# A change to a kernel

A Trainium2 kernel in raw Bass. Each change is traced through the code before it is run; then its result is given, and at the end why.

## The inputs

From the reference program:

~~~python
D_MODEL = 1024
BATCH = 1
SEQ = 512
DEPTH = 1
D_G = D_MODEL // 4
N_GROUPS = 5
D_MIX = N_GROUPS * D_G
N_SUB = 4
HEAD_DIM = D_G // N_SUB
CONV_A = 3
CONV_D = 31
CHUNK = 128
POOL_WINDOWS = (2, 4, 8, 16)
MEM_LEN = 256
LN_EPS = 1e-5
DEEPNORM_ALPHA = (2.0 * DEPTH) ** 0.25
DEEPNORM_BETA = (8.0 * DEPTH) ** -0.25
SPLIT_SIZES = (D_G, D_G, D_G, D_G, D_G, D_G, D_G, D_G, D_G, D_MIX)
D_IN = sum(SPLIT_SIZES)
SPLIT_OFFSETS = tuple(int(o) for o in np.cumsum(SPLIT_SIZES)[:-1])
DEPTH_2 = 2
N_MIXERS = 2
N_MLSTM = (DEPTH_2 + 1) // 2
N_HGRN = DEPTH_2 // 2
CHUNK_2 = 64
M_HEADS = 8
M_DV = D_MODEL // M_HEADS
M_DQK = M_DV // 2
M_QK = M_HEADS * M_DQK
M_V = M_HEADS * M_DV
M_PROJ = 2 * M_QK + 2 * M_V + 2 * M_HEADS
CONV_K = 4
IGATE_CAP = 15.0
HG_EXPAND = 128
HG_HEADS = D_MODEL // HG_EXPAND
HG_DK = HG_EXPAND
HG_DV = D_MODEL // HG_HEADS
HG_PROJ = 2 * HG_HEADS * HG_DK + 2 * D_MODEL
D_FF = 2816
N_EXPERTS = 8
TOP_K = 2
D_FF_EXPERT = D_FF // 2
EPS = 1e-6
NEG = -1e30
def setup_inputs(seed=0):
    out = dict(first_inputs(seed))
    for name, value in second_inputs(seed + 1).items():
        if name != "x":
            out[name + "_2"] = value
    return out
def setup_inputs(seed=0):
    import zlib
    import numpy as np
    out = dict(_drawn_inputs(seed))
    spreads = {}
    factors = {'mem': 3.363,
     'sg_ln_g': 8.0,
     'sg_ln_b': 8.0,
     'sg_b': 4.582,
     'pool_scale': 3.612,
     'cc_dw_b': 8.0,
     'cc_ln_g': 6.406,
     'cc_ln_b': 6.761,
     'w_kv': 3.581,
     'norm1_w_2': 5.624,
     'norm2_w_2': 3.582,
     'final_norm_w_2': 8.894,
     'm_i_bias_2': 8.0,
     'm_conv_b_2': 55.938,
     'm_norm_w_2': 8.0,
     'h_norm_w_2': 8.0}
    for name, (base, spread) in spreads.items():
        noise = np.random.default_rng([zlib.crc32(name.encode()), seed]).standard_normal(out[name].shape)
        drawn = base * np.exp(spread * noise) if base else spread * noise
        out[name] = __import__('jax').numpy.asarray(drawn.astype(out[name].dtype))
    for name, factor in factors.items():
        out[name] = (out[name] * factor).astype(out[name].dtype)
    return out
~~~

## The kernel

This version passes the check below. Parts that the changes do not touch are left out, as marked.

~~~python
from contextlib import ExitStack
import concourse.bass as bass
from concourse import mybir
F32 = mybir.dt.float32
U32 = mybir.dt.uint32
ALU = mybir.AluOpType
ACT = mybir.ActivationFunctionType
AX = mybir.AxisListType.X
P = 128
S = 512
ST = S // P
D = 1024
KD = D // P
DG = 256
MEM = 256
TAPS_A, TAPS_D, TAPS_M = 3, 31, 4
HEADS = 8
FF = 2816
FFE = FF // 2
KF = FF // P
KE = FFE // P
EXPERTS = 8
ALPHA = 2.0 ** 0.25
SLOTS = 8
SLOT = 11 * P
BANKS = 4
BIG = 1e30
# ... lines 28 to 36 stand in the diff
          ("lb", 8), ("h_norm", 8), ("mi_b", 1), ("mf_b", 1)]
CONSTS = [("ident", P), ("tri", P), ("neg", P), ("restart", S), ("pinv", 32), ("pwin", 2), ("eps5", 1),
          ("eps6", 1), ("iota", EXPERTS), ("one", 1), ("before", P), ("first_row", EXPERTS), ("tok_id", ST)]
STREAM = [("kv", 4, KD), ("in", 28, KD), ("out", 8, 10), ("m_in", 24, KD), ("m_out", 8, KD),
          ("ffn_up", 2 * KF, KD), ("ffn_down", 16, KE), ("h_in", 32, KD), ("h_out", 8, KD)]
def columns(table):
    at, out = 0, {}
    for name, n in table:
        out[name] = (at, at + n)
        at += n
    return out, at
PCOL, NPAR = columns(PARAMS)
CCOL, NCST = columns(CONSTS)
class Link:
    def __init__(self, sem):
        self.sem, self.n = sem, 0
    def on(self, eng):
        def step(ins):
            self.n += 1
            ins.then_inc(self.sem, 1)
            eng.wait_ge(self.sem, self.n)
            return ins
        return step
class Stream:
    def __init__(self):
        self.uses, self.last, self.done = [0] * SLOTS, [0] * SLOTS, 0
    def place(self, n, kt, dram):
        plan = Plan()
        plan.n, plan.kt, plan.dram = n, kt, dram
        plan.done = self.done
        plan.uses = list(self.uses)
        plan.free = list(self.last)
        for b in range(n):
            self.uses[b % SLOTS] += 1
            self.last[b % SLOTS] = self.done + b + 1
        self.done += n
# ... lines 73 to 75 left out
def rows(i, n):
    return slice(i * n, (i + 1) * n)
class Chip:
    def __init__(self, nc, ctx):
        self.nc, self.ctx = nc, ctx
        sb = self.sb
        self.X = sb("x_res", [P, KD, S])
        self.HN = sb("x_norm", [P, KD, S])
        self.A = sb("act", [P, 32, S])
        self.W = sb("work", [P, 18, S])
        self.ring = sb("ring", [P, SLOTS, SLOT])
        self.par = sb("par", [P, NPAR])
        self.cst = sb("cst", [P, NCST])
        self.ones128 = sb("ones128", [P, P])
        self.ones256 = sb("ones256", [P, P])
        self.ones1024 = sb("ones1024", [P, P])
        self.ones = sb("ones", [P, P])
        self.lvl = sb("lvl", [P, 8, P], U32)
        self.sel = sb("sel", [HEADS, HEADS, P])
        self.sgw = sb("sgw", [P, 4, P])
        self.sgb = sb("sgb", [P, 2, P])
        self.plw = sb("plw", [P, 2, P])
        self.pw = sb("pw", [P, 2, DG])
        self.gw = sb("gw", [P, KD, 16])
        self.rw = sb("rw", [P, KD, EXPERTS])
# ... lines 101 to 108 stand in the diff
        self.d_rows = dram("normed_rows", (S, D))
        self.d_result = dram("expert_rows", (PASSES * ROWS, D))
        self.ps = ctx.enter_context(nc.psum_tensor("banks", [P, 8, S], F32))
        self.loaded = [self.sem(f"slot{s}_loaded") for s in range(SLOTS)]
        self.blocks_done = self.sem("blocks_done")
        self.evac = self.sem("blocks_out")
        self.vlink, self.alink, self.glink, self.plink = (Link(self.sem(n)) for n in
                                                          ("dve_step", "act_step", "pool_step", "pe_step"))
        self.norm_in, self.norm_mean, self.norm_cent, self.norm_sq, self.norm_var, self.norm_std = (
            self.sem(n) for n in ("norm_in", "norm_mean", "norm_centred", "norm_squared", "norm_var", "norm_std"))
        self.norms = self.means = self.waited = 0
        self.stored = self.sem("stored")
    def sb(self, name, shape, dt=F32):
        return self.ctx.enter_context(self.nc.sbuf_tensor("sb_" + name, shape, dt))
    def sem(self, name):
        return self.ctx.enter_context(self.nc.semaphore(name))
# ... lines 125 to 127 left out
    def c(self, name):
        a, b = CCOL[name]
        return self.cst[:, a:b]
def load_first(m, sp, plan):
    w = plan.kt * P
    for s in range(min(SLOTS, plan.n)):
        if plan.free[s]:
            sp.wait_ge(m.blocks_done, plan.free[s])
        sp.dma_start(m.ring[:, s, 0:w], plan.dram[s]).then_inc(m.loaded[s], 16)
def load_rest(m, sp, plan):
    w = plan.kt * P
    def load(b, s):
        sp.wait_ge(m.blocks_done, b + (plan.done + 1 - SLOTS))
        sp.dma_start(m.ring[:, s, 0:w], plan.dram[b]).then_inc(m.loaded[s], 16)
    turns = plan.n // SLOTS
    if turns > 1:
        with sp.Fori(1, turns) as i:
            for s in range(SLOTS):
                load(i * SLOTS + s, s)
    for b in range(max(turns, 1) * SLOTS, plan.n):
        load(b, b % SLOTS)
def product(m, pe, plan, block, loop=True, after=None):
    def one(b, s, use):
        pe.wait_ge(m.loaded[s], use * 16 + 16 * (plan.uses[s] + 1))
        out = b + (plan.done + 1 - BANKS)
        if not isinstance(out, int) or out > 0:
            pe.wait_ge(m.evac, out)
        block(m.ps[:, s % BANKS, :], m.ring[:, s, :]).then_inc(m.blocks_done, 1)
# ... lines 156 to 179 left out
class Norm:
    def __init__(self, m, v, ones, sq, std, eps, centred, waits=True, bank=4):
# ... lines 182 to 185 left out
        self.v, self.ones, self.sq, self.std, self.eps, self.bank = v, ones, sq, std, eps, bank
        self.n = v.shape[1]
    def pe(self, m, pe):
        bank, nt = m.ps[:, self.bank, :], self.n
# ... lines 190 to 196 left out
        bank = m.ps[:, self.bank + 1, :]
# ... lines 198 to 209 left out
    def root(self, m, act):
        act.wait_ge(m.norm_var, self.k)
        m.nc.scalar.activation(self.std, m.ps[:, self.bank + 1, :], ACT.Sqrt, bias=self.eps).then_inc(m.norm_std, 1)
    def dve(self, m, dve):
        if self.mean_k:
            dve.wait_ge(m.norm_mean, self.mean_k)
            mean = m.ps[:, self.bank, :].unsqueeze(1).broadcast_to([P, self.n, S])
            m.nc.vector.tensor_tensor(self.v, self.v, mean, ALU.subtract).then_inc(m.norm_cent, 1)
        dve.wait_ge(m.norm_std, self.k)
        m.vlink.on(dve)(m.nc.vector.reciprocal(self.std, self.std))
    def spread(self, n=None):
        return self.std.unsqueeze(1).broadcast_to([P, n or self.n, S])
def give(eng, ins, sem, count):
    ins.then_inc(sem, 1)
    eng.wait_ge(sem, count)
DA, DGT, XC, XA, BA, CA, V, U, Q, GATE = 0, 2, 4, 6, 8, 10, 12, 14, 16, 18
YA, YB, YC, YD, YE = 0, 2, 4, 6, 8
def stage_setup(m, a):
    nc = m.nc
    m.s_small, m.s_x, m.s_mem, m.s_gel, m.s_const = (m.sem(n) for n in ("small_loaded", "x_loaded", "mem_loaded",
                                                                        "table_loaded", "consts_set"))
    m.s_zero = m.sem("table_cleared")
    m.memT = m.W[:, 14:18, :].rearrange("p a (b c) -> p (a b) c", c=MEM)
    with nc.Block() as block:
        @block.sync
        def _(sp):
            sp.dma_start(m.memT, a["memT"]).then_inc(m.s_mem, 16)
            load_first(m, sp, m.plans["kv"])
            sp.dma_start(m.X[:], a["xT"]).then_inc(m.s_x, 16)
        @block.scalar
        def _(act):
# ... lines 241 to 248 left out
                              a["sgb"][h].partition_broadcast(64)).then_inc(m.s_small, 16)
            m.n_small = 16 * 16
            act.wait_ge(m.s_small, m.n_small)
            nc.scalar.activation(m.cond[:], m.p("c"), ACT.Silu).then_inc(m.alink.sem, 1)
            m.alink.n += 1
            act.wait_ge(m.alink.sem, m.alink.n)
        @block.vector
        def _(dve):
            step = m.vlink.on(dve)
            for t, v in ((m.ones128, 1 / P), (m.ones256, 1 / DG), (m.ones1024, 1 / D), (m.ones, 1.0)):
                step(nc.vector.memset(t[:], v))
        @block.gpsimd
        def _(pool):
# ... lines 262 to 267 stand in the diff
def stage_project(m):
    nc, A, W = m.nc, m.A, m.W
    chunk = [W[:, 2 + 2 * i:4 + 2 * i, :].rearrange("p a c -> p (a c)") for i in range(CHUNKS)]
    sums = [m.HN[:, 2 * i:2 * i + 2, :].rearrange("p a c -> p (a c)") for i in range(2)]
    chunk_in, chunk_used = [m.sem(f"cond_loaded{i}") for i in range(CHUNKS)], m.sem("cond_used")
    acc_ready, acc_done = m.sem("cond_summed"), m.sem("cond_out")
    kv, inn, out = m.plans["kv"], m.plans["in"], m.plans["out"]
    m.kT, m.vm = A[:, 28, :].rearrange("p (j c) -> p j c", c=MEM), A[:, 29, :].rearrange("p (t c) -> p t c", c=DG)
    m.conv = W[:, 10:12, :]
    with nc.Block() as block:
        @block.sync
        def _(sp):
            load_first(m, sp, inn)
            load_rest(m, sp, inn)
            load_first(m, sp, out)
        @block.tensor
        def _(pe):
            pe.wait_ge(m.s_mem, 16)
            keys, values = by_features(m, m.memT, KD), by_tokens(m, m.memT, KD, 2)
            turn = iter((keys, keys, values, values))
            product(m, pe, kv, lambda bank, w: next(turn)(bank, w))
# ... lines 289 to 298 left out
            product(m, pe, inn, by_features(m, m.X, KD), loop=False, after=spread_sums)
        @block.gpsimd
        def _(pool):
            for n in range(2 * 6 * KD * D // COND):
# ... lines 303 to 306 left out
        def _(act):
            step = m.alink.on(act)
            for b in range(4):
                act.wait_ge(m.blocks_done, kv.done + b + 1)
                if b < 2:
                    nc.scalar.activation(m.kT[:, b, :], m.ps[:, b, 0:MEM], ACT.Copy).then_inc(m.evac, 1)
                else:
                    nc.scalar.activation(m.vm[:, :, rows(b - 2, P)],
                                         m.ps[:, b, 0:2 * P].rearrange("p (t c) -> p t c", c=P),
                                         ACT.Copy).then_inc(m.evac, 1)
            for b in range(inn.n):
                act.wait_ge(m.blocks_done, inn.done + b + 1)
                how = (ACT.Sigmoid if DGT <= b < XC else ACT.Gelu_apprx_tanh if V <= b < Q else
                       ACT.Silu if b >= GATE else ACT.Copy)
                nc.scalar.activation(A[:, b, :], m.ps[:, b % BANKS, :], how).then_inc(m.evac, 1)
        @block.vector
        def _(dve):
            step = m.vlink.on(dve)
            ready = lambda tile: dve.wait_ge(m.evac, inn.done + tile)
# ... lines 326 to 388 left out
            for layer in range(2):
                for half, w in ((0, "norm1"), (1, "norm2")):
                    at = layer * 48 + half * 24 + 8
# ... lines 392 to 394 left out
def stage_mix(m):
    nc, A, W, ps = m.nc, m.A, m.W, m.ps
# ... lines 397 to 405 left out
    (vn_ready, vt_ready, vt_out, mixed, mixed_used, conv_ready, conv_act, pw_done, pool_done, score, score_top, probs,
     probs_scaled, pt_ready, pt_out, pv_done, masked, y_out) = (m.sem("mix_" + n) for n in (
# ... lines 408 to 410 left out
    with nc.Block() as block:
# ... lines 412 to 417 left out
        def _(pe):
# ... lines 419 to 443 left out
            for h in range(4):
# ... lines 445 to 455 left out
                        last = nc.tensor.transpose(ps[:, 4 + k, rows(t, P)], prob[:, t, rows(k, P)], m.c("ident"))
                last.then_inc(pt_ready, 1)
                pe.wait_ge(pt_out, h + 1)
                if h == 0:
                    pe.wait_ge(y_out, 1)
# ... lines 461 to 531 left out
    nc, step = m.nc, m.vlink.on(dve)
# ... lines 533 to 536 left out
def stage_out(m):
# ... lines 538 to 540 left out
    with nc.Block() as block:
# ... lines 542 to 550 left out
        def _(dve):
            for b in range(plan.n):
                dve.wait_ge(m.blocks_done, plan.done + b + 1)
                nc.vector.scalar_tensor_tensor(m.X[:, b, :], m.X[:, b, :], ALPHA, m.ps[:, b % BANKS, :], ALU.mult,
                                               ALU.add).then_inc(m.evac, 1)
            dve.wait_ge(m.evac, plan.done + plan.n)
# ... lines 557 to 579 left out
def stage_m_project(m):
    nc, A, W, ps = m.nc, m.A, m.W, m.ps
# ... lines 582 to 585 left out
    gates, gate_in, gate_soft, f_ready, em_in, conv_in, c_ready, cT_ready = (m.sem("m_" + n) for n in (
        "gates", "gate_rows", "gate_funcs", "forget", "floor_in", "conv_in", "decay", "decay_turned"))
    with nc.Block() as block:
# ... lines 589 to 593 left out
        def _(pe):
# ... lines 595 to 600 left out
            turn = iter([parts[0]] * 8 + [parts[1]] * 8 + [parts[0]] * 8)
# ... lines 602 to 608 left out
        def _(act):
# ... lines 610 to 614 left out
            for b in range(plan.n):
                act.wait_ge(m.blocks_done, plan.done + b + 1)
                how = ACT.Sigmoid if b >= 16 else ACT.Copy
                nc.scalar.activation(A[:, b, :], ps[:, b % BANKS, :], how).then_inc(m.evac, 1)
# ... lines 619 to 628 left out
        def _(dve):
# ... lines 630 to 646 left out
            for b in range(8):
                dve.wait_ge(m.evac, plan.done + b + 1)
# ... lines 649 to 660 left out
def stage_m_heads(m):
    nc, A, W, ps, g = m.nc, m.A, m.W, m.ps, m.g
    prob, dens, sq = W[:, 0:4, :], (W[:, 4, :], W[:, 11, :]), W[:, 5:6, :]
    dec = W[:, 6:10, :]
    spread, edge, decay, score, prob_ready, counted, summed = (m.sem("mh_" + n) for n in (
# ... lines 666 to 668 left out
    def totals(pe, h):
# ... lines 670 to 672 left out
        for bank in (6, 5):
# ... lines 674 to 676 left out
            last.then_inc(counted if bank == 6 else summed, 1)
# ... lines 678 to 748 left out
def stage_residual(m, name, act_in, kt, gate, nxt, halves=1):
    nc, plan = m.nc, m.plans[name]
    with nc.Block() as block:
# ... lines 752 to 757 left out
        def _(pe):
            parts = [by_features(m, act_in[:, h * kt:(h + 1) * kt, :], kt) for h in range(halves)]
            turn = iter(parts * plan.n)
            product(m, pe, plan, lambda bank, w: next(turn)(bank, w))
        @block.vector
        def _(dve):
            step = m.vlink.on(dve)
            for b in range(plan.n):
                dve.wait_ge(m.blocks_done, plan.done + b + 1)
                x = m.X[:, b // halves, :]
                nc.vector.scalar_tensor_tensor(x, m.ps[:, b % BANKS, :], gate(b // halves), x, ALU.mult,
                                               ALU.add).then_inc(m.evac, 1)
                if halves > 1:
                    dve.wait_ge(m.evac, plan.done + b + 1)
def stage_ffn(m):
    nc, A, W, ps = m.nc, m.A, m.W, m.ps
    plan = m.plans["ffn_up"]
    silu, = (m.sem("ffn_silu"),)
    pairs = SLOTS // 2
    with nc.Block() as block:
# ... lines 778 to 784 left out
        turns, rest = divmod(plan.n // 2, pairs)
        @block.scalar
        def _(act):
            def one(j, s):
                act.wait_ge(m.blocks_done, j * 2 + (plan.done + 1))
                out = j * 2 + (plan.done - 2)
                act.wait_ge(m.evac, out)
                nc.scalar.activation(W[:, s % 2, :], ps[:, 2 * s % BANKS, :], ACT.Silu).then_inc(silu, 1)
# ... lines 793 to 798 left out
        def _(dve):
            def one(j, s):
                dve.wait_ge(silu, j + 1)
                dve.wait_ge(m.blocks_done, j * 2 + (plan.done + 2))
                out = A[:, bass.ds(j, 1), :] if not isinstance(j, int) else A[:, j:j + 1, :]
                nc.vector.tensor_tensor(out, W[:, s % 2:s % 2 + 1, :], ps[:, (2 * s + 1) % BANKS:(2 * s + 1) % BANKS + 1, :],
                                        ALU.mult).then_inc(m.evac, 2)
# ... lines 806 to 814 left out
def stage_h_project(m):
    nc, A, W, ps = m.nc, m.A, m.W, m.ps
    plan = m.plans["h_in"]
    lb, oml, ex = m.small[:, 16:24], m.small[:, 24:32], m.small[:, 32:40]
    lb_in, lb_exp, both, log_in, log_out = (m.sem("h_" + n) for n in ("lb_in", "lb_exp", "sigmoids", "log_in", "logs"))
    with nc.Block() as block:
# ... lines 821 to 825 left out
        def _(pe):
            parts = by_features(m, m.HN, KD), by_tokens(m, m.HN, KD, ST)
            turn = iter([parts[0]] * 16 + [parts[1]] * 8 + [parts[0]] * 8)
            product(m, pe, plan, lambda bank, w: next(turn)(bank, w), loop=False)
        @block.scalar
        def _(act):
# ... lines 832 to 834 left out
            for b in range(plan.n):
                act.wait_ge(m.blocks_done, plan.done + b + 1)
                bank = ps[:, b % BANKS, :]
                if 8 <= b < 16:
                    nc.scalar.activation(W[:, b - 8, :], bank, ACT.Sigmoid, scale=-1.0).then_inc(both, 1)
                    nc.scalar.activation(A[:, b, :], bank, ACT.Sigmoid).then_inc(m.evac, 1)
                else:
                    nc.scalar.activation(A[:, b, :], bank, ACT.Copy if 16 <= b < 24 else ACT.Silu).then_inc(m.evac, 1)
# ... lines 843 to 848 left out
        def _(dve):
# ... lines 850 to 863 left out
            for h in range(HEADS):
                dve.wait_ge(m.evac, plan.done + 8 + h + 1)
# ... lines 866 to 875 left out
def stage_h_heads(m):
    nc, A, W, ps, H = m.nc, m.A, m.W, m.ps, m.HN
    t_ready, e_ready, q_ready, k_ready, level_done, level_out, edge_in, cross_in, cross_done, cross_out, \
        head_done = (m.sem("hh_" + n) for n in (
# ... lines 880 to 883 left out
    eq, ek, q1, k1, k0 = W[:, 14, :], W[:, 15, :], W[:, 16, :], W[:, 17, :], W[:, 8, 0:P]
# ... lines 885 to 903 left out
    with nc.Block() as block:
# ... lines 905 to 991 left out
        def _(dve):
# ... lines 993 to 1001 left out
            def finish(h, half):
                half = rows(half, S // 2)
# ... lines 1004 to 1012 left out
            for h in range(HEADS):
# ... lines 1014 to 1019 left out
                for j in range(1, LEVELS):
# ... lines 1021 to 1025 left out
                    if j == 4:
                        dve.wait_ge(edge_in, h + 1)
                        step(nc.vector.tensor_tensor(q1[:, P:], q[:, P:], eq[:, P:], ALU.mult))
                        step(nc.vector.tensor_tensor(k1[:, 0:3 * P], k[:, 0:3 * P], ek[:, 0:3 * P], ALU.mult))
                        step(nc.vector.tensor_scalar(ek[:, rows(3, P)], q1[:, rows(3, P)], eq[:, 3 * P - 1:3 * P],
                                                     None, ALU.mult))
                        give(dve, nc.vector.tensor_scalar(k0, k1[:, 0:P], eq[:, 2 * P - 1:2 * P], None, ALU.mult),
                             cross_in, h + 1)
                    if h and j == VALUES + 2:
                        take_values(h - 1)
            take(HEADS - 1, LEVELS - 1)
            for half in range(2):
                finish(HEADS - 2, half)
            take_values(HEADS - 1)
            for half in range(2):
                finish(HEADS - 1, half)
def stage_route(m):
    nc, A, W, ps = m.nc, m.A, m.W, m.ps
    tok = lambda i: W[:, i, 0:ST * EXPERTS].rearrange("p (t e) -> p t e", e=EXPERTS)
    col = lambda i: m.small[:, rows(i, ST)]
# ... lines 1046 to 1053 stand in the diff
        m.sem("r_" + n) for n in ("logits", "exp_in", "exp", "chosen", "ranks", "tables", "scattered", "row_turned",
                                  "row_out", "row_stored"))
    with nc.Block() as block:
        @block.tensor
        def _(pe):
            for t in range(ST):
                for k in range(KD):
                    last = nc.tensor.matmul(ps[:, 4, rows(t, EXPERTS)], m.HN[:, k, rows(t, P)], m.rw[:, k, :],
                                            start=(k == 0), stop=(k == KD - 1))
            last.then_inc(scored, 1)
            for t in range(ST):
                if t >= 2:
                    pe.wait_ge(row_out, t - 1)
                for k in range(KD):
                    last = nc.tensor.transpose(ps[:, 2 * (t % 2) + k // 4, rows(k % 4, P)], m.HN[:, k, rows(t, P)],
                                               m.c("ident"))
                last.then_inc(row_ready, 1)
            pe.wait_ge(chosen, 1)
            for t in range(ST):
                for s in range(t + 1):
                    nc.tensor.matmul(ps[:, 5, rows(t, EXPERTS)], m.c("before") if s == t else m.ones[:],
# ... lines 1075 to 1080 left out
        def _(act):
            for t in range(ST):
                act.wait_ge(row_ready, t + 1)
                give(act, nc.scalar.activation(turned[:, t, :].rearrange("p (a c) -> p a c", c=S),
                                               ps[:, 2 * (t % 2):2 * (t % 2) + 2, :], ACT.Copy), row_out, t + 1)
                act.dma_start(m.d_rows[rows(t, P), :], turned[:, t, :]).then_inc(row_stored, 16)
# ... lines 1087 to 1090 left out
        def _(pool):
            pool.wait_ge(tables, 1)
            for j in range(2):
                for t in range(ST):
                    nc.gpsimd.indirect_dma_start(
                        m.d_tokens, bass.IndirectOffsetOnAxis(ap=m.table[:, j * ST + t:j * ST + t + 1], axis=0),
                        m.table[:, 2 * ST + t:2 * ST + t + 1], None).then_inc(scattered, 16)
            pool.wait_ge(scattered, 16 * 2 * ST)
        @block.vector
        def _(dve):
# ... lines 1101 to 1103 left out
            def best(l, top, one):
                step(nc.vector.tensor_reduce(top, l, AX, ALU.max))
                step(nc.vector.tensor_tensor(eq, l, wide(top), ALU.is_equal))
                step(nc.vector.tensor_tensor(eq, eq, over("iota"), ALU.mult))
                step(nc.vector.tensor_reduce(at, eq, AX, ALU.min))
                step(nc.vector.tensor_tensor(one, over("iota"), wide(at), ALU.is_equal))
            best(logits, top1, one1)
            step(nc.vector.scalar_tensor_tensor(l2, one1, -BIG, logits, ALU.mult, ALU.add))
            best(l2, top2, one2)
            give(dve, nc.vector.tensor_tensor(both, one1, one2, ALU.add), chosen, 1)
            give(dve, nc.vector.tensor_tensor(w2, top2, top1, ALU.subtract), exp_in, 1)
            dve.wait_ge(exp_out, 1)
            step(nc.vector.tensor_scalar(w1, w2, 1.0, None, ALU.add))
            step(nc.vector.reciprocal(w1, w1))
# ... lines 1118 to 1133 stand in the diff
    nc, A, W, ps = m.nc, m.A, m.W, m.ps
    up, down = 2 * KE, KD
    total = up + down
    done = m.stream.done
# ... lines 1138 to 1196 stand in the diff
            passes(sp, body)
# ... lines 1198 to 1283 stand in the diff
    gate2 = gate_of(m, 1, 1)
    row = lambda i: A[:, 2 * i:2 * i + 2, :].rearrange("p a c -> p (a c)")
    gathered, mixed, turned = [m.sem(f"c_gathered{t}") for t in range(ST)], m.sem("c_mixed"), m.sem("c_turned")
    with nc.Block() as block:
        @block.gpsimd
        def _(pool):
            def gather(table):
                for t in range(ST):
                    for j in range(2):
                        nc.gpsimd.indirect_dma_start(
# ... lines 1294 to 1304 stand in the diff
            step = m.vlink.on(dve)
            for t in range(ST):
                dve.wait_ge(gathered[t], 32)
                a1, a2 = row(2 * t), row(2 * t + 1)
                step(nc.vector.tensor_scalar(a1, a1, m.w12[:, t:t + 1], None, ALU.mult))
                give(dve, nc.vector.scalar_tensor_tensor(a1, a2, m.w12[:, ST + t:ST + t + 1], a1, ALU.mult, ALU.add),
                     mixed, t + 1)
            dve.wait_ge(turned, 1)
            for k in range(KD):
                step(nc.vector.scalar_tensor_tensor(m.X[:, k, :], ps[:, k, :], gate2(k), m.X[:, k, :], ALU.mult,
                                                    ALU.add))
        @block.tensor
        def _(pe):
            for t in range(ST):
                pe.wait_ge(mixed, t + 1)
                for k in range(KD):
                    last = nc.tensor.transpose(ps[:, k, rows(t, P)], row(2 * t)[:, rows(k, P)], m.c("ident"))
            last.then_inc(turned, 1)
def stage_final(m, a):
    nc = m.nc
    norm = Norm(m, m.X[:], m.ones1024[:], m.W[:, 0:8, :], m.W[:, 8, :], m.c("eps6"), False, waits=False)
    ready = m.sem("out_ready")
    with nc.Block() as block:
# ... lines 1328 to 1334 left out
        def _(dve):
            norm.dve(m, dve)
            for i in range(KD):
                nc.vector.scalar_tensor_tensor(m.HN[:, i, :], m.X[:, i, :], m.p("final", i), norm.std, ALU.mult,
                                               ALU.mult).then_inc(ready, 1)
        @block.sync
        def _(sp):
            for i in range(KD):
                sp.wait_ge(ready, i + 1)
                sp.dma_start(a["out"][:, i, :], m.HN[:, i, :]).then_inc(m.stored, 16)
            sp.wait_ge(m.stored, 16 * KD)
# ... lines 1346 to 1376 left out
def lay_out(np, i):
# ... lines 1378 to 1380 left out
    row = lambda v: np.pad(v.reshape(HEADS, 1), ((0, P - HEADS), (0, 0)))
# ... lines 1382 to 1408 left out
    m_in, up = i["m_w_in_2"][0], 2 * HEADS
    out["gw"] = tiles(m_in[:, -up:])
    order = [12, 13, 14, 15, 10, 11, 0, 1, 2, 3, 4, 5, 8, 9, 6, 7, 16, 17] + list(range(18, 28))
# ... lines 1412 to 1419 left out
    pair = lambda g, u: np.stack([weight_blocks(np, g), weight_blocks(np, u)], 1).reshape(-1, P, D)
# ... lines 1421 to 1426 left out
def kernel(**inputs):
# ... lines 1428 to 1437 left out
    got = r.results[0]["out"]
    return np.ascontiguousarray(got.transpose(2, 1, 0)).reshape(1, S, D)
~~~

## The check

Each version is built for the chip and then run in the instruction-level simulator with its race detector on. The run must end, and the outputs must be finite and agree with the reference within bounds. A version can fail by a data race, a semaphore race, a deadlock, NaN or inf, wrong values, a read of memory that it has not written, or a refusal by the build. The simulator fills memory that was never written with NaN and refuses most reads of bytes that still belong to an earlier tile.

## Change 1, to the kernel above

~~~diff
--- before.py
+++ after.py
@@ -28,9 +28,11 @@
 COND = 1024
 CHUNKS = 4
 CAP = 192
-PASSES = -(-S // CAP)
-TAIL = CAP - P
-ROWS = EXPERTS * CAP
+CAPS = (CAP, 192, 160, 160, 144, 128, 128, 128)
+FIRST = tuple(sum(CAPS[:r]) for r in range(EXPERTS))
+GATHERS = -(-sum(CAPS) // P)
+ROWS = GATHERS * P
+PASSES = max(-(-min(S, 2 * S // max(r + 1, 2)) // CAPS[r]) for r in range(EXPERTS))
 PARAMS = [("conv_a", TAPS_A * 2), ("sg_g", 2), ("sg_b", 2), ("pool_s", 2), ("dw_w", TAPS_D * 2), ("dw_b", 2),
           ("cc_g", 2), ("cc_b", 2), ("ln_g", 8), ("ln_b", 8), ("c", 8), ("ada_b", 96), ("norm1", 16),
           ("norm2", 16), ("final", 8), ("m_conv_w", TAPS_M * 8), ("m_conv_b", 8), ("m_norm", 8),
@@ -101,8 +103,10 @@
         self.mod = sb("mod", [P, 96])
         self.cond = sb("cond", [P, KD])
         self.small = sb("small", [P, 64])
-        self.table = sb("table", [P, 3 * ST + 2 * EXPERTS + 1], U32)
-        self.zero = sb("zero", [EXPERTS, PASSES * CAP], U32)
+        self.table = sb("table", [P, 3 * ST + GATHERS + 1 + EXPERTS], U32)
+        self.rank_caps = sb("rank_caps", [P, EXPERTS])
+        self.rank_first = sb("rank_first", [P, EXPERTS])
+        self.zero = sb("zero", [EXPERTS, PASSES * ROWS // EXPERTS], U32)
         self.w12 = sb("w12", [P, 2 * ST])
         dram = lambda n, shape, dt=F32: nc.dram_tensor(n, shape, dt, kind="Internal").ap()
         self.d_tokens = dram("tokens_of_expert", (PASSES * ROWS, 1), U32)
@@ -262,6 +266,9 @@
             step = m.glink.on(pool)
             for lo, j in ((0, 64), (64, 0)):
                 step(nc.gpsimd.memset(m.plw[lo:lo + 64, :, j:j + 64], 0.0))
+            for r in range(EXPERTS):
+                step(nc.gpsimd.memset(m.rank_caps[:, r:r + 1], float(CAPS[r])))
+                step(nc.gpsimd.memset(m.rank_first[:, r:r + 1], float(FIRST[r])))
             step(nc.gpsimd.memset(m.zero[:], 0))
             pool.dma_start(m.d_tokens.rearrange("(e r) o -> e (r o)", e=EXPERTS), m.zero[:]).then_inc(m.s_zero, 16)
             pool.wait_ge(m.s_zero, 16)
@@ -1046,8 +1053,15 @@
     wide = lambda c: c.unsqueeze(2).broadcast_to([P, ST, EXPERTS])
     over = lambda n: m.c(n).unsqueeze(1).broadcast_to([P, ST, EXPERTS])
     logits, l2, eq, one1, one2, both, place = (tok(i) for i in range(7))
+    pair = lambda i: W[:, i, 64:64 + EXPERTS * EXPERTS].rearrange("p (e r) -> p e r", r=EXPERTS)
+    greater, is_rank, picked = (pair(i) for i in range(3))
+    key, rank, cap, first, limit, spare = (W[:, 3, 64 + 8 * i:72 + 8 * i] for i in range(6))
+    of_row = lambda t: t.unsqueeze(2).broadcast_to([P, EXPERTS, EXPERTS])
+    of_col = lambda t: t.unsqueeze(1).broadcast_to([P, EXPERTS, EXPERTS])
+    tokens_wide = lambda t: t.unsqueeze(1).broadcast_to([P, ST, EXPERTS])
     top1, top2, at, slot1, slot2 = (col(i) for i in range(5))
     most = m.small[:, 20:21]
+    over_at = 3 * ST + GATHERS
     w1, w2 = m.w12[:, 0:ST], m.w12[:, ST:2 * ST]
     turned = W[:, 8:16, :].rearrange("p (t a) c -> p t (a c)", t=ST)
     scored, exp_in, exp_out, chosen, placed, tables, scattered, row_ready, row_out, row_stored = (
@@ -1118,16 +1132,34 @@
             step(nc.vector.tensor_tensor(w2, w2, w1, ALU.mult))
             dve.wait_ge(placed, 1)
             ranks = ps[:, 5, 0:(ST + 1) * EXPERTS].rearrange("p (t e) -> p t e", e=EXPERTS)
-            step(nc.vector.tensor_tensor(place, ranks[:, 0:ST, :], over("first_row"), ALU.add))
+            counts = ranks[:, ST, :]
+            step(nc.vector.scalar_tensor_tensor(key, counts, float(EXPERTS), m.c("iota"), ALU.mult, ALU.subtract))
+            step(nc.vector.tensor_tensor(greater, of_col(key), of_row(key), ALU.is_gt))
+            step(nc.vector.tensor_reduce(rank, greater, AX, ALU.add))
+            step(nc.vector.tensor_scalar(rank, rank, float(-EXPERTS), None, ALU.add))
+            step(nc.vector.tensor_tensor(is_rank, of_row(rank), of_col(m.c("iota")), ALU.is_equal))
+            step(nc.vector.tensor_tensor(picked, is_rank, of_col(m.rank_caps[:]), ALU.mult))
+            step(nc.vector.tensor_reduce(cap, picked, AX, ALU.add))
+            step(nc.vector.tensor_tensor(picked, is_rank, of_col(m.rank_first[:]), ALU.mult))
+            step(nc.vector.tensor_reduce(first, picked, AX, ALU.add))
+            step(nc.vector.tensor_tensor(place, ranks[:, 0:ST, :], tokens_wide(first), ALU.add))
+            step(nc.vector.tensor_scalar(spare, cap, -1.0, float(ROWS), ALU.mult, ALU.add))
             for n in range(1, PASSES):
-                step(nc.vector.tensor_scalar(eq, ranks[:, 0:ST, :], float(n * CAP), float(ROWS - CAP), ALU.is_ge,
-                                             ALU.mult))
+                step(nc.vector.tensor_scalar(limit, cap, float(n), None, ALU.mult))
+                step(nc.vector.tensor_tensor(eq, ranks[:, 0:ST, :], tokens_wide(limit), ALU.is_ge))
+                step(nc.vector.tensor_tensor(eq, eq, tokens_wide(spare), ALU.mult))
                 step(nc.vector.tensor_tensor(place, place, eq, ALU.add))
             for one, slot in ((one1, slot1), (one2, slot2)):
                 step(nc.vector.tensor_tensor(one, one, place, ALU.mult))
                 step(nc.vector.tensor_reduce(slot, one, AX, ALU.add))
-            step(nc.vector.tensor_reduce(most, ranks[:, ST, :], AX, ALU.max))
-            step(nc.vector.tensor_copy(m.table[:, 3 * ST + 2 * EXPERTS:], most))
+            step(nc.vector.tensor_tensor(cap, counts, cap, ALU.subtract))
+            step(nc.vector.tensor_reduce(most, cap, AX, ALU.max))
+            step(nc.vector.tensor_scalar(most, most, 0.0, None, ALU.max))
+            step(nc.vector.tensor_copy(m.table[:, over_at:over_at + 1], most))
+            step(nc.vector.tensor_tensor(picked, is_rank, of_row(m.c("iota")), ALU.mult))
+            step(nc.vector.tensor_reduce(key, picked.rearrange("p e r -> p r e"), AX, ALU.add))
+            step(nc.vector.tensor_scalar(key, key, float(EXPERTS), None, ALU.add))
+            step(nc.vector.tensor_copy(m.table[:, over_at + 1:over_at + 1 + EXPERTS], key))
             step(nc.vector.tensor_copy(m.table[:, 2 * ST:3 * ST], m.c("tok_id")))
             give(dve, nc.vector.tensor_copy(m.table[:, 0:2 * ST], m.small[:, 3 * ST:5 * ST]), tables, 1)
 def stage_experts(m, a):
@@ -1138,59 +1170,63 @@
     used = [len(range(s, total, SLOTS)) for s in range(SLOTS)]
     uses = list(m.stream.uses)
     per_pass = EXPERTS * total
-    rows_of = lambda i: m.table[:, 3 * ST + i * EXPERTS:3 * ST + (i + 1) * EXPERTS]
-    most = m.table[0:1, 3 * ST + 2 * EXPERTS:3 * ST + 2 * EXPERTS + 1]
-    tokens = m.d_tokens.rearrange("(p e r) o -> p r (e o)", e=EXPERTS, r=CAP)
+    over_at = 3 * ST + GATHERS
+    over = m.table[0:1, over_at:over_at + 1]
+    token_rows = m.table[:, 3 * ST:3 * ST + GATHERS]
+    tokens = m.d_tokens.rearrange("(p t q) o -> p q (t o)", t=GATHERS, q=P)
     order = m.sem("e_order")
-    BUFS = 4
-    got = [(W[:, 4 * i:4 * i + 2, :].rearrange("p a c -> p (a c)"),
-            W[0:TAIL, 4 * i + 2:4 * i + 4, :].rearrange("p a c -> p (a c)")) for i in range(BUFS)]
-    three = lambda t: t.rearrange("p a c -> p (a c)").rearrange("p (k c) -> p k c", c=CAP)
+    BUFS = 8
+    got = [W[:, 2 * i:2 * i + 2, :].rearrange("p a c -> p (a c)") for i in range(BUFS)]
+    got_used = [len(range(i, GATHERS, BUFS)) for i in range(BUFS)]
     flat = A[:].rearrange("p a c -> p (a c)")
-    hid = flat[:, 24 * S:24 * S + KE * CAP].rearrange("p (k c) -> p k c", c=CAP)
-    yT = three(A[:, 29:32, :])
+    xT = flat[:, 0:KD * ROWS].rearrange("p (k c) -> p k c", c=ROWS)
+    hid = flat[:, KD * ROWS:KD * ROWS + KE * CAP].rearrange("p (k c) -> p k c", c=CAP)
+    yT = flat[:, KD * ROWS + KE * CAP:KD * ROWS + (KE + KD) * CAP].rearrange("p (k c) -> p k c", c=CAP)
     silu_t = [W[:, 16 + i, 0:CAP] for i in range(2)]
-    out_rows = [m.HN[:, 0:2, :], m.HN[0:TAIL, 2:4, :]]
-    idx_in, got_in, turned, turned_out, silu, hidden, y_out, y_turned, y_rows, y_stored, gathers = (
-        m.sem("e_" + n) for n in ("rows_in", "gathered", "turned", "turned_out", "silu", "hidden", "y", "y_turned",
-                                  "y_rows", "y_stored", "pass_done"))
+    out_rows = [(m.HN[:, 4 * i:4 * i + 2, :], m.HN[:, 4 * i + 2:4 * i + 4, :]) for i in range(2)]
+    need = [-(-(FIRST[r] + CAPS[r]) // P) for r in range(EXPERTS)]
+    stores = [0]
+    for r in range(EXPERTS):
+        stores.append(stores[-1] + (2 if CAPS[r] > P else 1))
+    idx_in, turned, turned_out, silu, y_turned, y_copied, y_stored = (
+        m.sem("e_" + n) for n in ("rows_in", "turned", "turned_out", "silu", "y_turned", "y_copied", "y_stored"))
     got_sem = [m.sem(f"e_gathered{i}") for i in range(BUFS)]
     def passes(eng, body):
         body(0)
-        n = eng.value_load(most, min_val=0, max_val=S)
-        with eng.If(n > CAP):
+        n = eng.value_load(over, min_val=0, max_val=S)
+        with eng.If(n > 0):
             with eng.Fori(1, PASSES) as p:
                 body(p)
+    def first_pass(p):
+        return isinstance(p, int)
     with nc.Block() as block:
         @block.gpsimd
         def _(pool):
             def body(p):
-                if not isinstance(p, int):
-                    pool.wait_ge(y_stored, p * (32 * EXPERTS) + 16)
-                pool.dma_start(rows_of(0), tokens[p, 0:P, :],
-                               allow_slow_non_contiguous=True).then_inc(idx_in, 16)
-                pool.dma_start(rows_of(1)[0:TAIL, :], tokens[p, P:CAP, :],
-                               allow_slow_non_contiguous=True).then_inc(idx_in, 16)
-                pool.wait_ge(idx_in, p * 32 + 32)
+                if not first_pass(p):
+                    pool.wait_ge(y_stored, p * (16 * stores[EXPERTS]))
+                    pool.sem_inc(order, 1)
+                pool.dma_start(token_rows, tokens[p], allow_slow_non_contiguous=True).then_inc(idx_in, 16)
+                pool.wait_ge(idx_in, p * 16 + 16)
                 pool.sem_inc(order, 1)
-                for e in range(EXPERTS):
-                    if e >= BUFS:
-                        pool.wait_ge(turned, p * EXPERTS + (e - BUFS + 1))
+                for i in range(GATHERS):
+                    if i >= BUFS:
+                        pool.wait_ge(turned, p * GATHERS + (i - BUFS + 1))
                         pool.sem_inc(order, 1)
-                    for i, n in ((0, P), (1, TAIL)):
-                        nc.gpsimd.indirect_dma_start(
-                            got[e % BUFS][i], None, m.d_rows,
-                            bass.IndirectOffsetOnAxis(ap=rows_of(i)[0:n, e:e + 1], axis=0)
-                        ).then_inc(got_sem[e % BUFS], 16)
+                    nc.gpsimd.indirect_dma_start(
+                        got[i % BUFS], None, m.d_rows,
+                        bass.IndirectOffsetOnAxis(ap=token_rows[:, i:i + 1], axis=0)
+                    ).then_inc(got_sem[i % BUFS], 16)
             passes(pool, body)
         @block.sync
         def _(sp):
             def body(p):
-                with sp.Fori(0, EXPERTS) as e:
+                with sp.Fori(0, EXPERTS) as r:
+                    e = sp.value_load(m.table[0:1, bass.ds(r + (over_at + 1), 1)], min_val=0, max_val=EXPERTS - 1)
                     for b in range(total):
                         s = b % SLOTS
                         prev = b - SLOTS if b >= SLOTS else (used[s] - 1) * SLOTS + s - total
-                        sp.wait_ge(m.blocks_done, p * per_pass + e * total + (done + prev + 1))
+                        sp.wait_ge(m.blocks_done, p * per_pass + r * total + (done + prev + 1))
                         src = a["w_moe_up"][e * up + b] if b < up else a["w_moe_down"][e * down + (b - up)]
                         w = D if b < up else FFE
                         sp.dma_start(m.ring[:, s, 0:w], src).then_inc(m.loaded[s], 16)
@@ -1198,86 +1234,113 @@
         @block.tensor
         def _(pe):
             def body(p):
-                for e in range(EXPERTS):
-                    pe.wait_ge(got_sem[e % BUFS], p * (32 * (EXPERTS // BUFS)) + 32 * (e // BUFS + 1))
-                    if not isinstance(p, int) or e:
-                        pe.wait_ge(turned_out, p * EXPERTS + e)
+                def turn(i):
+                    pe.wait_ge(got_sem[i % BUFS], p * (16 * got_used[i % BUFS]) + 16 * (i // BUFS + 1))
+                    if not first_pass(p) or i >= 2:
+                        pe.wait_ge(turned_out, p * GATHERS + (i - 1))
                     for k in range(KD):
-                        bank, col = 4 + k // 2, (k % 2) * CAP
-                        nc.tensor.transpose(ps[:, bank, col:col + P], got[e % BUFS][0][:, rows(k, P)], m.c("ident"))
-                        last = nc.tensor.transpose(ps[:, bank, col + P:col + CAP], got[e % BUFS][1][:, rows(k, P)],
-                                                   m.c("ident")[0:TAIL, 0:TAIL])
+                        last = nc.tensor.transpose(ps[:, 4 + 2 * (i % 2) + k // 4, rows(k % 4, P)],
+                                                   got[i % BUFS][:, rows(k, P)], m.c("ident"))
                     last.then_inc(turned, 1)
-                pe.wait_ge(turned_out, p * EXPERTS + EXPERTS)
-                pe.sem_inc(order, 1)
-                with pe.Fori(0, EXPERTS) as e:
+                def turn_result(r):
+                    pe.wait_ge(m.evac, p * per_pass + (r * total + done + total))
+                    pe.wait_ge(turned_out, p * GATHERS + need[min(r + 1, EXPERTS - 1)])
+                    for k in range(KD):
+                        last = nc.tensor.transpose(ps[:, 4 + k // 4, rows(k % 4, P)], yT[:, k, 0:P], m.c("ident"))
+                    tail = CAPS[r] - P
+                    for k in range(KD if tail else 0):
+                        last = nc.tensor.transpose(ps[0:tail, 6 + k // 4, rows(k % 4, P)], yT[:, k, P:CAPS[r]],
+                                                   m.c("ident"))
+                    last.then_inc(y_turned, 1)
+                if not first_pass(p):
+                    pe.wait_ge(y_copied, p * stores[EXPERTS])
+                    pe.sem_inc(order, 1)
+                for i in range(need[0]):
+                    turn(i)
+                for r in range(EXPERTS):
+                    base, cap = r * total + done, CAPS[r]
+                    pe.wait_ge(turned_out, p * GATHERS + need[r])
+                    pe.sem_inc(order, 1)
                     for b in range(total):
                         s = b % SLOTS
-                        pe.wait_ge(m.loaded[s], p * (16 * used[s] * EXPERTS) + e * (16 * used[s]) +
-                                   16 * (uses[s] + b // SLOTS + 1))
+                        if b == 4 and r:
+                            turn_result(r - 1)
+                        if b == up:
+                            if r and r < EXPERTS - 1:
+                                pe.wait_ge(y_copied, p * stores[EXPERTS] + stores[r])
+                                pe.sem_inc(order, 1)
+                            for i in range(need[r], need[min(r + 1, EXPERTS - 1)]):
+                                turn(i)
+                            pe.wait_ge(m.evac, p * per_pass + (base + up))
+                            pe.sem_inc(order, 1)
+                        pe.wait_ge(m.loaded[s], p * (16 * used[s] * EXPERTS) + 16 * (uses[s] + r * used[s] + b // SLOTS + 1))
                         prev = b - BANKS if b >= BANKS else max(range(b, total, BANKS)) - total
-                        pe.wait_ge(m.evac, p * per_pass + e * total + (done + prev + 1))
+                        pe.wait_ge(m.evac, p * per_pass + (base + prev + 1))
                         kt = KD if b < up else KE
-                        if b == up:
-                            pe.wait_ge(hidden, p * (KE * EXPERTS) + e * KE + KE)
                         for k in range(kt):
-                            act = flat[:, bass.ds(e * (3 * S) + k * CAP, CAP)] if b < up else hid[:, k, :]
-                            last = nc.tensor.matmul(ps[:, b % BANKS, 0:CAP], m.ring[:, s, rows(k, P)], act,
+                            act = xT[:, k, FIRST[r]:FIRST[r] + cap] if b < up else hid[:, k, 0:cap]
+                            last = nc.tensor.matmul(ps[:, b % BANKS, 0:cap], m.ring[:, s, rows(k, P)], act,
                                                     start=(k == 0), stop=(k == kt - 1))
                         last.then_inc(m.blocks_done, 1)
-                    pe.wait_ge(m.evac, p * per_pass + e * total + (done + total))
-                    pe.wait_ge(turned_out, p * EXPERTS + EXPERTS)
-                    pe.wait_ge(y_rows, p * EXPERTS + e + 1)
-                    for k in range(KD):
-                        nc.tensor.transpose(ps[:, 4 + k // 4, rows(k % 4, P)], yT[:, k, 0:P], m.c("ident"))
-                        last = nc.tensor.transpose(ps[0:TAIL, 6 + k // 4, rows(k % 4, P)], yT[:, k, P:CAP],
-                                                   m.c("ident"))
-                    last.then_inc(y_turned, 1)
+                turn_result(EXPERTS - 1)
             passes(pe, body)
         @block.scalar
         def _(act):
             def body(p):
-                for e in range(EXPERTS):
-                    act.wait_ge(turned, p * EXPERTS + (e + 1))
-                    give(act, nc.scalar.activation(
-                        flat[:, 3 * S * e:3 * S * (e + 1)].rearrange("p (b c) -> p b c", c=2 * CAP),
-                        ps[:, 4:8, 0:2 * CAP], ACT.Copy), turned_out, p * EXPERTS + (e + 1))
-                with act.Fori(0, EXPERTS) as e:
-                    base = p * per_pass + e * total
+                def take_turned(i):
+                    act.wait_ge(turned, p * GATHERS + (i + 1))
+                    pair = 4 + 2 * (i % 2)
+                    nc.scalar.activation(xT[:, :, rows(i, P)],
+                                         ps[:, pair:pair + 2, :].rearrange("p a (b c) -> p (a b) c", c=P),
+                                         ACT.Copy).then_inc(turned_out, 1)
+                def take_result(r):
+                    n, tail = stores[r], CAPS[r] - P
+                    act.wait_ge(y_turned, p * EXPERTS + (r + 1))
+                    if not first_pass(p) or r >= 2:
+                        freed = stores[r - 1] if r else stores[EXPERTS - 1] - stores[EXPERTS]
+                        act.wait_ge(y_stored, p * (16 * stores[EXPERTS]) + 16 * freed)
+                    main, rest = out_rows[r % 2]
+                    nc.scalar.activation(main, ps[:, 4:6, :], ACT.Copy).then_inc(y_copied, 1)
+                    if tail:
+                        nc.scalar.activation(rest[0:tail], ps[0:tail, 6:8, :], ACT.Copy).then_inc(y_copied, 1)
+                    act.wait_ge(y_copied, p * stores[EXPERTS] + stores[r + 1])
+                    row = p * ROWS + FIRST[r]
+                    act.dma_start(m.d_result[bass.ds(row, P), :],
+                                  main.rearrange("p a c -> p (a c)")).then_inc(y_stored, 16)
+                    if tail:
+                        act.dma_start(m.d_result[bass.ds(row + P, tail), :],
+                                      rest[0:tail].rearrange("p a c -> p (a c)")).then_inc(y_stored, 16)
+                for i in range(need[0]):
+                    take_turned(i)
+                for r in range(EXPERTS):
+                    base, cap = r * total + done, CAPS[r]
                     for j in range(KE):
-                        act.wait_ge(m.blocks_done, base + (done + 2 * j + 1))
-                        act.wait_ge(m.evac, base + (done + 2 * (j - 1) if j > 1 else done + 2 * (j - 1 + KE) - total))
-                        nc.scalar.activation(silu_t[j % 2], ps[:, 2 * j % BANKS, 0:CAP], ACT.Silu).then_inc(silu, 1)
+                        if j == 2 and r:
+                            take_result(r - 1)
+                        act.wait_ge(m.blocks_done, p * per_pass + (base + 2 * j + 1))
+                        act.wait_ge(m.evac, p * per_pass + (base + max(2 * (j - 1), 0)))
+                        nc.scalar.activation(silu_t[j % 2][:, 0:cap], ps[:, 2 * j % BANKS, 0:cap],
+                                             ACT.Silu).then_inc(silu, 1)
+                    for i in range(need[r], need[min(r + 1, EXPERTS - 1)]):
+                        take_turned(i)
                     for d in range(down):
                         b = up + d
-                        act.wait_ge(m.blocks_done, base + (done + b + 1))
-                        nc.scalar.activation(yT[:, d, :], ps[:, b % BANKS, 0:CAP], ACT.Copy).then_inc(m.evac, 1)
-                    act.wait_ge(y_turned, p * EXPERTS + e + 1)
-                    act.wait_ge(y_stored, p * (32 * EXPERTS) + e * 32 + 16)
-                    nc.scalar.activation(out_rows[0], ps[:, 4:6, :], ACT.Copy).then_inc(y_out, 1)
-                    nc.scalar.activation(out_rows[1], ps[0:TAIL, 6:8, :], ACT.Copy).then_inc(y_rows, 1)
-                    act.wait_ge(y_out, p * EXPERTS + e + 1)
-                    act.wait_ge(y_rows, p * EXPERTS + e + 2)
-                    row = p * (EXPERTS * CAP) + e * CAP
-                    for i, n, at in ((0, P, 0), (1, TAIL, P)):
-                        act.dma_start(m.d_result[bass.ds(row + at, n), :],
-                                      out_rows[i].rearrange("p a c -> p (a c)")).then_inc(y_stored, 16)
-                act.wait_ge(y_stored, p * (32 * EXPERTS) + (32 * EXPERTS + 16))
-            act.sem_inc(y_rows, 1)
-            act.sem_inc(y_stored, 16)
+                        act.wait_ge(m.blocks_done, p * per_pass + (base + b + 1))
+                        nc.scalar.activation(yT[:, d, 0:cap], ps[:, b % BANKS, 0:cap], ACT.Copy).then_inc(m.evac, 1)
+                take_result(EXPERTS - 1)
+                act.wait_ge(y_stored, p * (16 * stores[EXPERTS]) + 16 * stores[EXPERTS])
+                act.sem_inc(order, 1)
             passes(act, body)
         @block.vector
         def _(dve):
             def body(p):
-                with dve.Fori(0, EXPERTS) as e:
-                    base = p * per_pass + e * total
+                for r in range(EXPERTS):
+                    base, cap = r * total + done, CAPS[r]
                     for j in range(KE):
-                        dve.wait_ge(silu, p * (KE * EXPERTS) + e * KE + (j + 1))
-                        dve.wait_ge(m.blocks_done, base + (done + 2 * j + 2))
-                        nc.vector.tensor_tensor(hid[:, j, :], silu_t[j % 2], ps[:, (2 * j + 1) % BANKS, 0:CAP],
-                                                ALU.mult).then_inc(m.evac, 2)
-                        dve.wait_ge(m.evac, base + (done + 2 * j + 2))
-                        dve.sem_inc(hidden, 1)
+                        dve.wait_ge(silu, p * (KE * EXPERTS) + (r * KE + j + 1))
+                        dve.wait_ge(m.blocks_done, p * per_pass + (base + 2 * j + 2))
+                        nc.vector.tensor_tensor(hid[:, j, 0:cap], silu_t[j % 2][:, 0:cap],
+                                                ps[:, (2 * j + 1) % BANKS, 0:cap], ALU.mult).then_inc(m.evac, 2)
             passes(dve, body)
 def stage_combine(m):
     nc, A, W, ps = m.nc, m.A, m.W, m.ps
@@ -1294,11 +1357,11 @@
                             row(2 * t + j), None, table,
                             bass.IndirectOffsetOnAxis(ap=m.table[:, j * ST + t:j * ST + t + 1], axis=0)
                         ).then_inc(gathered[t], 16)
-            most = m.table[0:1, 3 * ST + 2 * EXPERTS:3 * ST + 2 * EXPERTS + 1]
-            n = pool.value_load(most, min_val=0, max_val=S)
-            with pool.If(n > CAP):
+            over = m.table[0:1, 3 * ST + GATHERS:3 * ST + GATHERS + 1]
+            n = pool.value_load(over, min_val=0, max_val=S)
+            with pool.If(n > 0):
                 gather(m.d_result)
-            with pool.If(n <= CAP):
+            with pool.If(n <= 0):
                 gather(m.d_result[0:ROWS, :])
         @block.vector
         def _(dve):
~~~

### Trace

1. Hunks in order.
   - Constants: per-rank `CAPS`, `FIRST`, `GATHERS`, `ROWS`, `PASSES`.
   - Chip: `table`, `zero` resized; `rank_caps`, `rank_first` added.
   - Setup: 16 Pool memsets.
   - Route: scratch in W tiles 0 to 3; rank, cap and first-row arithmetic; `table` columns 22 to 30.
   - Experts, Pool and SP: 10 gathers through 8 buffers; weights addressed by a loaded expert number.
   - Experts, PE, ACT and DVE: unrolled over ranks; banks 4 to 7 shared by row and result transposes; semaphores `turned`, `turned_out`, `y_turned`, `y_copied`, `y_stored`; `out_rows` double-buffered in HN.
   - Combine: tests `n > 0`.

2. Constants. The sum of `CAPS` is 1232, so `GATHERS`=10 and `ROWS`=1280. `FIRST` = 0,192,384,544,704,848,976,1104. `PASSES`: ranks 0 to 2 need ceil(512/192), ceil(512/192), ceil(341/160) = 3, and the rest need less. `need` = 2,3,5,6,7,8,9,10. `stores` = 0,2,4,6,8,10,11,12,13. `zero` is 480 words by 8 rows = 3840 = 3*1280, which matches `d_tokens`. SBUF use falls, since `zero` shrinks from 2304 to 1920 bytes per partition.

3. Is the ranking right? `best` takes a minimum over `eq * iota`, so `iota` is negative, consistent with e-8. `key` = 8*count - iota orders experts with ties to the lower number. `greater[e,r]` is key[r] > key[e]; its sum minus 8 matches the `iota` coding. `place` = rank + first, plus n*(ROWS - cap) after n passes, which is row p*1280 + first + (rank - p*cap). The expert list sums `is_rank * iota[e]` over e and adds 8. All sound. Only one tensor input is in PSUM in each instruction. W columns 64 to 127 avoid the `tok` columns 0 to 31.

4. Do the A regions fit? `xT` takes 10240, `hid` ends at 12352 and `yT` at 13888, under 16384. `got` uses W 0 to 15 and `silu_t` W 16 and 17. Padding rows 1232 to 1279 gather token 0, from the zeroed `d_tokens`, so nothing unwritten is read.

5. Gather ring. For i=8, Pool waits `turned` >= 1, meaning PE has finished tile 0, and that PE turn itself waited `got_sem[0]` >= 16. The second use targets 32. One semaphore per buffer keeps these increments apart. For later passes `16 * got_used` is 32 for buffers 0 and 1 and 16 for the rest, which is right.

6. Row transposes in banks 4 to 7. `turn(i)` uses pair 4 or 6 and waits `turned_out` >= i-1, so tile i-2 is copied. Rank 0 turns tiles 0, 1, then 2; rank 1 turns 3 and 4; rank 6 turns tile 9; rank 7 turns none. Before turning in rank r, PE waits `y_copied` >= `stores[r]`, so result r-1 has left the banks. In pass 1, i=0 waits 9, covering tile 8. Could rank 7 overwrite result 6 in `turn_result(7)`? Its `m.evac` wait needs rank 7's down copies, which follow ACT's own `act.wait_ge(y_copied, ...)` in `take_result(6)`. Ordered.

7. `hid`, `silu_t`, `yT`. `silu_t[j % 2]` waits `evac` >= base+2(j-1), so tile j-2 is consumed; j=0 and 1 wait for the whole previous rank. PE enters the down blocks after `evac` >= base+22. `yT` for rank r+1 is written after `take_result(r)` has waited `y_turned` >= r+1. No gap.

8. Deadlock? In rank 1, PE does `turn_result(0)` at b=4. ACT meets `take_result(0)` at j=2 after silu 0 and 1, which need blocks 0 and 2 only. PE then waits `y_copied` >= 2 at b=22, which ACT has already supplied. The chain moves. SP's `value_load` with a register-indexed column is a new form, but the printed lines show nothing that forbids it.

9. `y_stored`. The old code waited `e * 32 + 16` over a starting 16, which is every store issued so far. The new line is `freed = stores[r - 1]` with `act.wait_ge(y_stored, p * (16 * stores[EXPERTS]) + 16 * freed)`, reached from r=2. By hand in pass 0: `take_result(0)` issues two stores, total 32, and waits for none. `take_result(1)` skips the wait and issues two more, total 64. `take_result(2)` waits for `16 * stores[1]` = 32, then overwrites `out_rows[0]`, which result 0's DMAs read.

10. Can that 32 come from elsewhere? Result 1's stores post to the same semaphore and no line makes them wait for result 0's. Each DMA's 16 is a count of separate engine completions. The Trainium skill's DMA page says two DMAs in flight sharing a semaphore can let a wait for the earlier one pass on the later one's increments, and advises one semaphore per in-flight slot. It also denies FIFO completion per issuing engine, so issuing both from ACT does not close this. Result 0's 64-partition tail could lag while result 1's 128-partition store supplies the missing counts.

11. Does a later line close it? Before the wait, ACT waits only `y_turned` and `y_copied`, which say nothing about stores. Result 1's stores were issued a whole rank earlier, so in simulated time they have probably landed, but that is timing and not an order. `take_result(3)` through `take_result(7)` repeat the shape. The end-of-pass wait for 208 is exact.

12. Weighing. Routing arithmetic, shapes, bank turns and progress hold as printed. The one fault is the partial count on `y_stored`, with two results' stores in flight on one semaphore. It lies on the first pass's main path whatever the routing. The follow-on overwrite of `out_rows[0]` is the same fault seen as data. The forecast is that the race detector reports the ambiguous wait as a semaphore race; the remaining doubt is whether it treats ACT's queue as ordered.

Verdict before the run: it fails with a semaphore race (chance of passing: 17 in 100).

### Result

The version failed with a semaphore race.

~~~text
SemaphoreRace: Activation (I-15149) waits for semaphore $201 e_y_stored >= 32, which can be met by Activation (I-15035) (incremented it to 16), Activation (I-15036) (incremented it to 32) and also by Activation (I-15094) (incremented it to 48), Activation (I-15095) (incremented it to 64): on hardware the wait may pass after either.
~~~

## Trying a fix

Steps 9 to 11 found this: `take_result(2)` waits `e_y_stored` >= 32 for result 0's stores (I-15035, I-15036), but result 1's (I-15094, I-15095) add to the same count unordered. A repair can keep one result's stores in flight per semaphore, so each `out_rows` slot gets its own.

~~~diff
--- before.py
+++ after.py
@@ -1189,6 +1189,8 @@
     for r in range(EXPERTS):
         stores.append(stores[-1] + (2 if CAPS[r] > P else 1))
-    idx_in, turned, turned_out, silu, y_turned, y_copied, y_stored = (
-        m.sem("e_" + n) for n in ("rows_in", "turned", "turned_out", "silu", "y_turned", "y_copied", "y_stored"))
+    idx_in, turned, turned_out, silu, y_turned, y_copied = (
+        m.sem("e_" + n) for n in ("rows_in", "turned", "turned_out", "silu", "y_turned", "y_copied"))
+    y_stored = [m.sem(f"e_y_stored{i}") for i in range(2)]
+    slot_stores = lambda i, end: sum(stores[q + 1] - stores[q] for q in range(i, end, 2))
     got_sem = [m.sem(f"e_gathered{i}") for i in range(BUFS)]
     def passes(eng, body):
@@ -1205,5 +1207,6 @@
             def body(p):
                 if not first_pass(p):
-                    pool.wait_ge(y_stored, p * (16 * stores[EXPERTS]))
+                    for i in range(2):
+                        pool.wait_ge(y_stored[i], p * (16 * slot_stores(i, EXPERTS)))
                     pool.sem_inc(order, 1)
                 pool.dma_start(token_rows, tokens[p], allow_slow_non_contiguous=True).then_inc(idx_in, 16)
@@ -1297,7 +1300,7 @@
                     n, tail = stores[r], CAPS[r] - P
                     act.wait_ge(y_turned, p * EXPERTS + (r + 1))
+                    sent = y_stored[r % 2]
                     if not first_pass(p) or r >= 2:
-                        freed = stores[r - 1] if r else stores[EXPERTS - 1] - stores[EXPERTS]
-                        act.wait_ge(y_stored, p * (16 * stores[EXPERTS]) + 16 * freed)
+                        act.wait_ge(sent, p * (16 * slot_stores(r % 2, EXPERTS)) + 16 * slot_stores(r % 2, r))
                     main, rest = out_rows[r % 2]
                     nc.scalar.activation(main, ps[:, 4:6, :], ACT.Copy).then_inc(y_copied, 1)
@@ -1307,8 +1310,8 @@
                     row = p * ROWS + FIRST[r]
                     act.dma_start(m.d_result[bass.ds(row, P), :],
-                                  main.rearrange("p a c -> p (a c)")).then_inc(y_stored, 16)
+                                  main.rearrange("p a c -> p (a c)")).then_inc(sent, 16)
                     if tail:
                         act.dma_start(m.d_result[bass.ds(row + P, tail), :],
-                                      rest[0:tail].rearrange("p a c -> p (a c)")).then_inc(y_stored, 16)
+                                      rest[0:tail].rearrange("p a c -> p (a c)")).then_inc(sent, 16)
                 for i in range(need[0]):
                     take_turned(i)
@@ -1329,5 +1332,6 @@
                         nc.scalar.activation(yT[:, d, 0:cap], ps[:, b % BANKS, 0:cap], ACT.Copy).then_inc(m.evac, 1)
                 take_result(EXPERTS - 1)
-                act.wait_ge(y_stored, p * (16 * stores[EXPERTS]) + 16 * stores[EXPERTS])
+                for i in range(2):
+                    act.wait_ge(y_stored[i], p * (16 * slot_stores(i, EXPERTS)) + 16 * slot_stores(i, EXPERTS))
                 act.sem_inc(order, 1)
             passes(act, body)
~~~

Each slot's wait now counts every store issued on its semaphore, and the next ones are issued after it. A pass adds 7 stores on slot 0 and 6 on slot 1, 13 together; the end of `body` and Pool's later passes wait for both totals. The patch adds one semaphore. A hidden second fault remains possible: rows 1232 to 1279 of `d_result` are never written, yet lie inside `m.d_result[0:ROWS, :]`, though no index names them. Chance of passing: 77 in 100.

The patched version passed the check.

The run confirms that two counts, one per `out_rows` slot, satisfy the checker; the patched version was not run on a chip. The patch cures the fault and gives up none of the two-buffer overlap, at the price of one semaphore. The output does not show whether passes after the first ran, so their Pool and ACT counts rest on the arithmetic, and no run tested any hunk alone. The printed lines show no other place to mend.

## Why change 1 failed

The deciding rule is on the Trainium skill's DMA page: completion is not FIFO per issuing engine, and two DMAs in flight that share a semaphore can satisfy each other's waits. A run on hardware could store wrong rows: ACT may overwrite `out_rows[0]` while a DMA still reads it.

Before the change one `y_stored` was enough, because `p * (32 * EXPERTS) + e * 32 + 16`, over a starting 16, asked for every store issued so far.

The trace in hindsight. The forecast was right. Steps 9 and 10 decided it and hold. Step 11 is too narrow where it says ACT waits only `y_turned` and `y_copied`: between result 1's stores and the wait it also waits `blocks_done`, `evac` and `turned`, but none of these counts stores, so its conclusion stands. Recounted: 13 stores per pass give 208, the caps sum to 1232, and `take_result(3)` waits 64 with result 2's stores outstanding. Step 11's "probably landed" was a guess, rightly given no weight. The result settles step 12's doubt for this wait: the checker does not take ACT's queue as ordering these stores' increments of `e_y_stored`. The patched version keeps the register-indexed `value_load` of step 8, so the checker accepts it. It also passed with rows 1232 to 1279 of `d_result` unwritten, which the forecast of the try had named as a risk.

To carry over. When a change double-buffers a DMA's source and relaxes "all stores so far" to "all but the latest", check whether the newer store increments the same semaphore without being ordered after the increments that the wait counts. If so, the partial count does not show that the older stores have landed. A semaphore per buffer mends this and keeps the overlap; waiting for all stores issued so far also mends it, but gives the overlap up.
